# A change to a kernel

A Trainium2 kernel in Tile. Each change is traced through the code before it is run; then its result is given, and at the end why.

## The inputs

From the reference program:

~~~python
D_MODEL = 2048
BATCH = 1
SEQ = 256
DEPTH = 1
EPS = 1e-6
SSD_WIDTH = D_MODEL // 2
SSD_HEAD_DIM = 64
SSD_HEADS = SSD_WIDTH // SSD_HEAD_DIM
SSD_GROUPS = 2
SSD_STATE = 128
SSD_CONV = 4
SSD_CHUNK = 128
ATT_WIDTH = D_MODEL - SSD_WIDTH
ATT_HEAD_DIM = 128
ATT_HEADS = ATT_WIDTH // ATT_HEAD_DIM
ATT_KV_HEADS = 4
IDX_HEADS = 16
IDX_HEAD_DIM = 64
IDX_TOPK_MAX = 256
Q_BLOCK = 128
D_FF = 4 * D_MODEL
MIX_WIDTH = SSD_WIDTH + ATT_WIDTH
DT_COL_SCALE = 0.1
N_Z = SSD_WIDTH
N_BC = SSD_GROUPS * SSD_STATE
CONV_CH = SSD_WIDTH + 2 * N_BC
N_DT = SSD_HEADS
N_Q = ATT_HEADS * ATT_HEAD_DIM
N_KV = ATT_KV_HEADS * ATT_HEAD_DIM
N_QI = IDX_HEADS * IDX_HEAD_DIM
N_KI = IDX_HEAD_DIM
N_WI = IDX_HEADS
IN_SIZES = (N_Z, CONV_CH, N_DT, N_Q, N_KV, N_KV, N_QI, N_KI, N_WI)
IN_WIDTH = N_Z + CONV_CH + N_DT + N_Q + 2 * N_KV + N_QI + N_KI + N_WI
kernel_name = "hymba_ssd_dsa_hybrid"
_drawn_inputs = setup_inputs
def setup_inputs(seed: int = 0) -> dict:
    key = jax.random.key(seed)
    ks = jax.random.split(key, 20)
    f32 = jnp.float32
    nrm = lambda k, shape, s: jax.random.normal(k, shape, f32) * s
    gain = lambda k, shape: 1.0 + 0.02 * jax.random.normal(k, shape, f32)
    x = jax.random.normal(ks[0], (BATCH, SEQ, D_MODEL), f32)
    col_scale = jnp.ones((IN_WIDTH,), f32).at[N_Z + CONV_CH:N_Z + CONV_CH + N_DT].set(DT_COL_SCALE)
    w_in = nrm(ks[1], (DEPTH, D_MODEL, IN_WIDTH), D_MODEL ** -0.5) * col_scale
    conv_w = nrm(ks[2], (DEPTH, SSD_CONV, CONV_CH), SSD_CONV ** -0.5)
    conv_b = nrm(ks[3], (DEPTH, CONV_CH), 0.01)
    u = jax.random.uniform(ks[4], (DEPTH, SSD_HEADS), f32)
    dt0 = jnp.exp(u * (jnp.log(0.1) - jnp.log(0.001)) + jnp.log(0.001))
    dt_bias = dt0 + jnp.log(-jnp.expm1(-dt0))
    a_log = jnp.log(jax.random.uniform(ks[5], (DEPTH, SSD_HEADS), f32, 1.0, 16.0))
    d_skip = 1.0 + 0.1 * jax.random.normal(ks[6], (DEPTH, SSD_HEADS), f32)
    return {
        "x": x,
        "g_mix": gain(ks[7], (DEPTH, D_MODEL)),
        "w_in": w_in,
        "conv_w": conv_w,
        "conv_b": conv_b,
        "dt_bias": dt_bias,
        "a_log": a_log,
        "d_skip": d_skip,
        "g_ssd": gain(ks[8], (DEPTH, SSD_WIDTH)),
        "g_q": gain(ks[9], (DEPTH, ATT_HEAD_DIM)),
        "g_k": gain(ks[10], (DEPTH, ATT_HEAD_DIM)),
        "g_kidx": gain(ks[11], (DEPTH, IDX_HEAD_DIM)),
        "w_out": nrm(ks[12], (DEPTH, MIX_WIDTH, D_MODEL), MIX_WIDTH ** -0.5),
        "g_mlp": gain(ks[13], (DEPTH, D_MODEL)),
        "w_up": nrm(ks[14], (DEPTH, D_MODEL, D_FF), D_MODEL ** -0.5),
        "w_down": nrm(ks[15], (DEPTH, D_FF, D_MODEL), D_FF ** -0.5),
    }
def setup_inputs(seed=0):
    import zlib
    import numpy as np
    out = dict(_drawn_inputs(seed))
    spreads = {}
    factors = {'conv_b': 7.509, 'g_ssd': 4.752, 'g_q': 8.0, 'g_k': 8.0, 'g_kidx': 4.74, 'g_mlp': 3.415}
    for name, (base, spread) in spreads.items():
        noise = np.random.default_rng([zlib.crc32(name.encode()), seed]).standard_normal(out[name].shape)
        drawn = base * np.exp(spread * noise) if base else spread * noise
        out[name] = __import__('jax').numpy.asarray(drawn.astype(out[name].dtype))
    for name, factor in factors.items():
        out[name] = (out[name] * factor).astype(out[name].dtype)
    return out
~~~

## The kernel

This version passes the check below. Parts that the changes do not touch are left out, as marked.

~~~python
from contextlib import ExitStack
import numpy as np
import concourse.bass as bass
import concourse.tile as tile
from concourse import mybir
from concourse._compat import with_exitstack
F32 = mybir.dt.float32
F32R = mybir.dt.float32r
I32 = mybir.dt.int32
AF = mybir.ActivationFunctionType
OP = mybir.AluOpType
AX = mybir.AxisListType
P = 128
D = 2048
T = 256
NB = T // P
KT = D // P
DFF = 8192
EPS = 1e-6
NEG = -3.0e38
TAKEN = -3.4e38
MASKED = -1.0e30
TOPK = 64
HP = 600
WARM = 9
WB = 5
RB = 4
SPARE = 64
SHIFT = 16
SHIFT_W = 32
RUN = 4
STEP = 16
CUTS = {(0, 0): 320, (2, 1): 144, (4, 0): 160, (6, 1): 160, (8, 0): 160}
FIRST_W = 32
Z0, XBC0, DT0, Q0, K0, V0, QI0, KI0, WI0, END = (
    0, 1024, 2560, 2576, 3600, 4112, 4624, 5648, 5712, 5728)
M0W = 304
IN_BLOCKS = [
    ("k", [(K0, V0)]),
    ("m0", [(KI0, END), (DT0, Q0), (V0, V0 + 208)]),
    ("qi", [(QI0, KI0)]),
# ... lines 42 to 48 left out
PAIRED = ("qi", "xbc")
VC = {}
# ... lines 51 to 54 left out
NVC = _at
VR = {}
# ... lines 57 to 60 left out
NVR = _at
@with_exitstack
def hymba_kernel(ctx: ExitStack, tc: tile.TileContext, xn, xt, w_in, w_out, w_up, w_down, vcol, vrow, out):
    nc = tc.nc
    ctx.enter_context(tc.manual_schedule(engines={nc.tensor.engine}))
    keep = ctx.enter_context(tc.tile_pool(name="keep", bufs=1))
    wts = ctx.enter_context(tc.tile_pool(name="wts", bufs=1))
    small = ctx.enter_context(tc.tile_pool(name="small", bufs=2))
    ps = ctx.enter_context(tc.tile_pool(name="ps", bufs=4, space=bass.MemoryType.PSUM))
    mid_stack = ExitStack()
    mid = mid_stack.enter_context(tc.tile_pool(name="mid", bufs=1))
    u4 = dict(tag="u4", bufs=6)
    u2 = dict(tag="u2", bufs=6)
    Y = dict(k=20, q=8, cb=11, pv=3, gate0=10, gate1=7, res=3, rr=16, conv=9, sc=2, dec=3, y=3)
    tasks = []
    done = set()
    def advance(t):
        try:
            t[1] = next(t[0])
        except StopIteration:
            tasks.remove(t)
            done.add(t[2])
    def spawn(task, name):
        tasks.append([task, 0, name])
        advance(tasks[-1])
    def step():
        for t in list(tasks):
            if isinstance(t[1], int) and t[1] > 0:
                t[1] -= 1
            elif not isinstance(t[1], str) or t[1] in done:
                advance(t)
    def need(name):
        while name not in done:
            step()
    def vcp(name, i=0):
        return vc[:, VC[name] + i:VC[name] + i + 1]
    def operands(src, n, load=None, shift=0, parts=2):
        pitch = (n + 63) // 64 * 64
        with tc.high_priority(offset=HP):
            raw = wts.tile([P, parts, pitch], F32, name="raw", tag="raw", bufs=RB)
            both = wts.tile([P, 2 * parts * pitch + SPARE], F32R, name="w2", tag="w2", bufs=WB)
            hi, lo = (both[:, shift + i * parts * pitch:shift + (i + 1) * parts * pitch]
                      .rearrange("p (k c) -> p k c", k=parts)[:, :, :n] for i in range(2))
            src = src.rearrange("p (k c) -> p k c", k=parts)
            step = parts if load is None else 1
            for i in range(0, parts, step):
                s = slice(i, i + step)
                nc.sync.dma_start(raw[:, s, :n], src[:, s])
                if load is not None:
                    load()
                nc.scalar.copy(hi[:, s], raw[:, s, :n])
                nc.vector.tensor_tensor(lo[:, s], raw[:, s, :n], hi[:, s].bitcast(F32), op=OP.subtract)
        return hi, lo
    other = []
    def interrupted(kind):
        yes = any(o != kind for o in other)
        other.clear()
        return yes
    def mp(name):
        other.append(name)
        return ps.tile([P, 512], F32, name=name, tag="mid")
    def accumulator():
        return ps.tile([P, 512], F32, name="acc", tag="acc")
    def walk(a):
        return a.rearrange("p (c k i) -> p k c i", k=STEP // RUN, i=RUN)
    def product(src, n, left, load=None, tail=None, cuts={(0, 0): 320}):
        acc = [accumulator(), accumulator()]
        last = KT if tail is None else KT - 4
        if not interrupted("product") or n != 512:
            cuts = {}
        def part(kt, out, b, wh, wl, new=False):
            s = slice(b * P, (b + 1) * P)
            ah, al = left(kt)
            go = walk if out.shape[-1] == n else (lambda a: a)
            at = [0, cuts[kt, b], n] if (kt, b) in cuts else [0, out.shape[-1]]
            for i, j in zip(at, at[1:]):
                nc.tensor.matmul(go(out[:, i:j]), ah[:, s], go(wh[:, i:j]), start=(new or kt == 0) and i == 0, stop=False,
                                 skip_group_check=True)
            nc.tensor.matmul(go(out), al[:, s], go(wh), start=False, stop=False, skip_group_check=True)
            nc.tensor.matmul(go(out), ah[:, s], go(wl), start=False, stop=(kt == KT - 1), skip_group_check=True)
        kept = []
        for kt in range(KT):
            if kt % 2 == 0:
                hi, lo = operands(src[kt // 2], n, load, SHIFT)
            wh, wl = hi[:, kt % 2], lo[:, kt % 2]
            if kt < last:
                for b in range(NB):
                    part(kt, acc[b][:, :n], b, wh, wl)
            else:
                kept.append((kt, wh, wl))
            step()
        if tail is not None:
            for kt, wh, wl in kept:
                part(kt, acc[0], 0, wh, wl)
            tail(0, slice(0, n), acc[0], True)
            c = slice(0, n // 2)
            for kt, wh, wl in kept:
                part(kt, acc[1][:, c], 1, wh[:, c], wl[:, c])
            tail(1, c, acc[1][:, c], True)
            c = slice(n // 2, n)
            tail(1, c, acc[1][:, c], False)
            rest = mp("acc_t")[:, c]
            for i, (kt, wh, wl) in enumerate(kept):
                part(kt, rest, 1, wh[:, c], wl[:, c], i == 0)
            tail(1, c, rest, True)
        other.append("product")
        return acc
    def product_t(src, right):
        acc = accumulator().rearrange("p (c t) -> p c t", c=2)
        for i in range(4):
            hi, lo = operands(src[i], 1024, shift=SHIFT, parts=1)
            c = i % 2
            for k in range(8):
                kt = 8 * (i // 2) + k
                x = right(kt)
                s = slice(k * P, (k + 1) * P)
                todo = [(hi, 0, 0, T), (lo, 0, 0, T), (hi, 0, T, T)]
                if interrupted("narrow"):
                    todo[:1] = [(hi, 0, 0, P), (hi, P, P, T - P)]
                for j, (w, at, fr, n) in enumerate(todo):
                    nc.tensor.matmul(acc[:, c, at:at + n], w[:, 0, s], x[:, fr:fr + n], start=(i + k + j == 0),
                                     stop=(i >= 2 and k == 7 and j == len(todo) - 1), skip_group_check=True)
                if k % 4 == 3:
                    step()
        other.append("narrow")
        return acc
    def product_w(src, right):
        acc = [accumulator(), accumulator()]
        for i in range(4):
            hi, lo = operands(src[i], 1024, shift=SHIFT_W, parts=1)
            out = acc[i % 2]
            for k in range(8):
                x = right(8 * (i // 2) + k)
                s = slice(k * P, (k + 1) * P)
                todo = [(hi, 0, 2 * T), (lo, 0, T)]
                if interrupted("wide"):
                    todo[:1] = [(hi, 0, FIRST_W), (hi, FIRST_W, 2 * T - FIRST_W)]
                for j, (w, at, n) in enumerate(todo):
                    nc.tensor.matmul(walk(out[:, at:at + n]), w[:, 0, s], walk(x[:, at:at + n]),
                                     start=(i < 2 and k + j == 0), stop=(i >= 2 and k == 7 and j == len(todo) - 1),
                                     skip_group_check=True)
                if k % 4 == 3:
                    step()
        other.append("wide")
        return acc
    ones = keep.tile([P, P], F32, name="ones")
    nc.gpsimd.memset(ones, 1.0)
    warm = small.tile([P, 1], F32, name="warm")
    nc.scalar.activation(warm, ones[:, :1], AF.Exp)
    pt = ps.tile([P, 512], F32, name="ps_w", tag="mid")
    for i in range(WARM):
        nc.tensor.matmul(pt[:, :P], ones, ones, start=True, stop=True)
    vc = keep.tile([P, NVC], F32, name="vc")
    keep.tile([P, 48], F32, name="gap0")
    hx = keep.tile([P, KT, 2 * T], F32R, name="hx")
    keep.tile([P, 16], F32, name="gap1")
    room = keep.tile([P, 4096], F32, name="room", tag="xr")
    x_done = []
    n_done = []
    ss1 = keep.tile([P, NB, 4], F32, name="ss1")
    def load_x():
        kt = len(x_done)
        if kt % 2 == 0:
            x_done.append(mid.tile([P, 2, T], F32, name="xT", **u4))
            nc.sync.dma_start(x_done[-1], xt[:, kt:kt + 2, :])
        else:
            x_done.append(x_done[-1])
        xT = x_done[-1][:, kt % 2, :]
        if kt == 0:
            nc.scalar.dma_start(vc, vcol)
        nc.scalar.activation(hx[:, kt, :T], xT, AF.Copy, scale=vcp("g_mix", kt))
        nc.vector.scalar_tensor_tensor(hx[:, kt, T:], xT, vcp("g_mix", kt), hx[:, kt, :T].bitcast(F32),
                                       op0=OP.mult, op1=OP.subtract)
    def load_n():
        n_done.append(None)
        if len(n_done) % 2 == 0 and len(n_done) <= 8:
            j = len(n_done) // 2 - 1
            t = mid.tile([P, NB, 512], F32, name="xrow", **u4)
            nc.sync.dma_start(t, xn[:, :, 512 * j:512 * j + 512])
            for b in range(NB):
                nc.scalar.activation(t[:, b, :], t[:, b, :], AF.Square, accum_out=ss1[:, b, j:j + 1])
    def h_left(kt):
        return hx[:, kt, :T], hx[:, kt, T:]
    in_off = {}
    off = 0
    for name, cols in IN_BLOCKS:
        n = sum(b - a for a, b in cols)
        in_off[name] = (off, n)
        off += n * D
    def in_block(name, load=None):
        o, n = in_off[name]
        src = w_in[o:o + n * D].rearrange("(g p c) -> g p c", g=8, p=P)
        return product(src, n, h_left, load)
    def in_pair(name, i):
        o = in_off[name][0] + i * 256 * D
        return product_t(w_in[o:o + 256 * D].rearrange("(h p c) -> h p c", h=4, p=P), lambda kt: hx[:, kt, :])
    first_of_all = tc.high_priority()
    first_of_all.__enter__()
    jp = keep.tile([P, P], I32, name="jp")
    nc.gpsimd.iota(jp, pattern=[[1, P]], base=0, channel_multiplier=-1)
    ident = keep.tile([P, P], F32, name="ident")
    nc.vector.tensor_scalar(ident, jp, 0.0, None, op0=OP.is_equal)
    le = keep.tile([P, P], F32, name="le")
    nc.vector.tensor_scalar(le, jp, 0.0, None, op0=OP.is_ge)
    gt = keep.tile([P, P], F32, name="gt")
    nc.vector.tensor_scalar(gt, jp, 0.0, None, op0=OP.is_lt)
    gtr = keep.tile([P, P], F32R, name="gtr")
    nc.vector.tensor_copy(gtr, gt)
    neg = keep.tile([P, T], F32, name="neg")
# ... lines 270 to 272 left out
    def rsqrt(dst, src, scale, name, v=nc.vector):
        shape = list(src.shape)
        h = small.tile(shape, F32, name=f"rx_{name}", tag="rx")
        v.tensor_scalar(h, src, 0.5 * scale, 0.5 * EPS, op0=OP.mult, op1=OP.add)
        y = small.tile(shape, I32, name=f"ry_{name}", tag="ry")
        v.tensor_scalar(y, h.bitcast(I32), -0.5, float(0x5F3759DF - (1 << 22) - (1 << 31)), op0=OP.mult, op1=OP.add)
        yf = y.bitcast(F32)
        t = small.tile(shape, F32, name=f"rt_{name}", tag="rt")
        for it in range(3):
            v.tensor_tensor(t, yf, yf, op=OP.mult)
            v.tensor_tensor(t, t, h, op=OP.mult)
            v.tensor_scalar(t, t, 1.5, None, op0=OP.subtract)
            v.tensor_tensor(dst if it == 2 else yf, t, yf, op=OP.mult)
    rstd = keep.tile([P, NB], F32, name="rstd")
    rrow = mid.tile([P, T], F32, name="rrow")
    vr = keep.tile([P, 48], F32, name="vr")
    def stats():
        nc.sync.dma_start(vr, vrow)
        sst1 = small.tile([P, NB], F32, name="sst1", tag="sst1")
        nc.vector.tensor_reduce(out=sst1, in_=ss1, axis=AX.X, op=OP.add)
        rsqrt(rstd, sst1, 1.0 / D, "x", nc.vector)
        done.add("rstd")
        dg = mid.tile([P, NB, P], F32, name="dg", **u2)
        for b in range(NB):
            nc.vector.tensor_scalar(dg[:, b, :], ident, rstd[:, b:b + 1], None, op0=OP.mult)
        yield Y["rr"]
        pt = mp("ps_r")
        for b in range(NB):
            nc.tensor.matmul(pt[:, b * P:(b + 1) * P], ones, dg[:, b, :], start=True, stop=True)
        nc.scalar.copy(rrow, pt[:, :T])
    def evac(dst, src, b):
        nc.scalar.activation(dst, src, AF.Copy, scale=rstd[:, b:b + 1])
    xdt = room[:, :2048].rearrange("p (c x) -> p c x", c=NB)
    v = room[:, 2048:3072].rearrange("p (c x) -> p c x", c=NB)
    kT = room[:, 3072:].rearrange("p (h k) -> p h k", h=4)
    def transposes(src, n, name):
        pt = mp(f"pt_{name}")
        for i in range(n):
            nc.tensor.transpose(pt[:, i * P:(i + 1) * P], src[:, i * P:(i + 1) * P], ident)
        return pt
    def head_norm(acc, dst, gain, name):
        if name[0] != "k":
            yield "rstd"
        s4 = small.tile([P, NB, 4], F32, name="s4", tag="s4")
        r4 = small.tile([P, NB, 4], F32, name="r4", tag="r4")
        src = []
        for b in range(NB):
            t = mid.tile([P, 512], F32, name="qn", **u2)
            src.append(t)
            if name[0] == "k":
                nc.scalar.copy(t, acc[b])
            else:
                evac(t, acc[b], b)
            sq = mid.tile([P, 512], F32, name="sq", **u2)
            nc.scalar.activation(sq, t, AF.Square)
            nc.vector.tensor_reduce(out=s4[:, b, :], in_=sq.rearrange("p (h d) -> p h d", h=4), axis=AX.X, op=OP.add)
        if name[0] == "k":
            yield "rstd"
# ... lines 331 to 335 left out
        for b in range(NB):
            s3 = src[b].rearrange("p (h d) -> p h d", h=4)
            nc.vector.tensor_tensor(s3, s3, r4[:, b, :, None].to_broadcast([P, 4, P]), op=OP.mult)
        yield Y[name[0]]
        for b in range(NB):
            p = transposes(src[b], 4, name)
            nc.scalar.activation(dst[b], p.rearrange("p (h t) -> p h t", h=4), AF.Copy, scale=gain)
            yield 0
    sm = [mid.tile([P, 96], F32, name=f"sm{b}") for b in range(NB)]
    kss = keep.tile([P, NB], F32, name="kss")
    krs = keep.tile([P, NB], F32, name="krs")
    kih = mid.tile([P, T], F32R, name="kih")
    kil = mid.tile([P, 2, T], F32R, name="kil")
    qis = []
    wis = mid.tile([P, NB, 16], F32, name="wis")
    def index_keys():
        for b in range(NB):
            j = small.tile([P, 64], F32, name="kj", tag="kj")
# ... lines 354 to 356 left out
        for b in range(NB):
            kd.append(mid.tile([P, 2, 64], F32, name=f"kd{b}", **u2))
# ... lines 359 to 371 left out
    def index_queries(acc):
        st = mid.tile([P, 4, T], F32R, name="qis", **u4)
        qis.append(st)
        s4 = st.rearrange("p (c r) t -> p c r t", r=2)
        for i in range(2):
            s, o = slice(64 * i, 64 * i + 64), slice(64 - 64 * i, 128 - 64 * i)
            nc.scalar.copy(s4[s, :, i, :], acc[s])
            nc.vector.tensor_tensor(s4[o, :, i, :], acc[s], s4[s, :, i, :].bitcast(F32), op=OP.subtract)
    def row(n, w=16):
        return vr[:, VR[n]:VR[n] + w]
    dt = mid.tile([P, NB, 16], F32, name="dt")
    adt = mid.tile([P, NB, 16], F32, name="adt")
    adh = mid.tile([P, NB, 16], F32R, name="adh")
    adl = mid.tile([P, NB, 16], F32R, name="adl")
    dst_ = mid.tile([P, 16], F32, name="dstate")
    eac = mid.tile([P, 16], F32, name="eac")
    def rates():
        ea = mid.tile([P, 16], F32, name="ea")
        nc.scalar.activation(ea, row("a_log"), AF.Exp)
        e = mid.tile([P, NB, 16], F32, name="sp_e")
        for b in range(NB):
            nc.vector.tensor_tensor(dt[:, b, :], sm[b][:, 80:96], row("dt_bias"), op=OP.add)
        na = mid.tile([P, NB, 16], F32, name="sp_a")
        nc.vector.scalar_tensor_tensor(na, dt, -1.0, dt, op0=OP.mult, op1=OP.max)
        nc.scalar.activation(e, na, AF.Exp, scale=-1.0)
        s = mid.tile([P, NB, 16], F32, name="sp_s")
# ... lines 398 to 400 left out
        u = mid.tile([P, NB, 16], F32, name="sp_u")
        nc.vector.tensor_tensor(u, s, s, op=OP.mult)
        pl = mid.tile([P, NB, 16], F32, name="sp_p")
# ... lines 404 to 419 left out
    amask = mid.tile([P, NB, T], F32, name="amask")
    def choose(b):
        nk = (b + 1) * P
        sc = mid.tile([P, T], F32, name=f"sc{b}", tag="sc", bufs=2)
        first = True
        for g in range(4):
# ... lines 426 to 430 left out
            for r in range(2):
                rl = mid.tile([P, 2, T], F32, name="rl", **u2)
# ... lines 433 to 441 left out
        for it in range(TOPK // 8):
            m8 = small.tile([P, 8], F32, name="m8", tag="m8")
# ... lines 444 to 448 left out
    def index():
        yield "index_keys"
        yield 5
        yield from choose(0)
        yield from choose(1)
    xs = mid.tile([P, NB, 1024], F32, name="xs")
    bc = mid.tile([P, 4, T], F32, name="bc")
    hd = lambda t: t.rearrange("p (h d) -> p h d", d=64)
    def conv(acc, i):
        pad = mid.tile([P, 2, T + 3], F32, name="pad", tag="pad", bufs=2)
        nc.gpsimd.memset(pad[:, :, :3], 0.0)
        nc.vector.tensor_tensor(pad[:, :, 3:], acc, rrow[:, None, :].to_broadcast([P, 2, T]), op=OP.mult)
        o = mid.tile([P, 2, T], F32, name="xc", **u2) if i < 4 else bc[:, 2 * (i - 4):2 * (i - 4) + 2, :]
# ... lines 462 to 479 left out
    bn = mid.tile([P, T], F32, name="bn")
    cbm = mid.tile([P, NB, 2, P], F32, name="cbm")
    def inputs():
        yield "conv3"
        xdd[0] = mid.tile([P, 1024], F32, name="xdd", **u4)
        nc.vector.tensor_tensor(hd(xdd[0]), hd(xdt[:, 0, :]), dst_[:, :, None].to_broadcast([P, 16, 64]), op=OP.mult)
    def states():
# ... lines 487 to 501 left out
        state = mid.tile([P, 1024], F32, name="state", **u4)
# ... lines 503 to 508 left out
    def ssd(c, g):
        m = []
        for q in range(2):
            h0 = 8 * g + 4 * q
            vvs = []
            for a in (adh, adl):
                vvs.append(mid.tile([P, 4, P], F32R, name="vv", tag="vv", bufs=4))
# ... lines 516 to 521 left out
            mt = mid.tile([P, 4, P], F32, name="mt", **u2)
# ... lines 523 to 531 left out
        half = xs[:, c, 512 * g:512 * g + 512]
        nc.vector.tensor_tensor(half, half, pt, op=OP.add)
        if c == 1:
            pt = mp("ps_yo")
            nc.tensor.matmul(pt, bc[:, 2 + g, P:], xdd[1][:, 512 * g:512 * g + 512], start=True, stop=True)
            t = mid.tile([P, 512], F32, name="yo", **u2)
# ... lines 538 to 540 left out
    def ssd_all():
        yield "states"
        yield 2
        for g in range(2):
            for c in range(NB):
                yield from ssd(c, g)
            done.add(f"ssd{g}")
    yah = mid.tile([P, 8, T], F32R, name="yah")
    yal = mid.tile([P, 8, T], F32R, name="yal")
    def split(hi, lo, k0, b, pt):
        p3 = pt.rearrange("p (k t) -> p k t", k=4)
        s = slice(b * P, (b + 1) * P)
        nc.scalar.copy(hi[:, k0:k0 + 4, s], p3)
        nc.vector.tensor_tensor(lo[:, k0:k0 + 4, s], p3, hi[:, k0:k0 + 4, s].bitcast(F32), op=OP.subtract)
    def attend(hp, b, qT):
        nk = (b + 1) * P
        L = mid.tile([P, 4, T], F32, name=f"L{b}", **u4)
        mx = small.tile([P, 4], F32, name="mx", tag="mx")
        sm4 = small.tile([P, 4], F32, name="sm4", tag="sm4")
        for r in range(2):
            pt = mp(f"ps_l{b}").rearrange("p (r k) -> p r k", r=2)
            for i in range(2):
                nc.tensor.matmul(pt[:, i, :nk], qT[:, 2 * r + i, :], kT[:, 2 * hp + r, :nk], start=True, stop=True)
            nc.vector.scalar_tensor_tensor(L[:, 2 * r:2 * r + 2, :nk], pt[:, :, :nk], float(P) ** -0.5,
                                           amask[:, b, None, :nk].to_broadcast([P, 2, nk]),
                                           op0=OP.mult, op1=OP.add)
        nc.vector.tensor_reduce(out=mx, in_=L[:, :, :nk], axis=AX.X, op=OP.max)
        nc.vector.tensor_scalar(mx, mx, -1.0, None, op0=OP.mult)
        for h in range(4):
# ... lines 570 to 575 left out
        for kb in range(b + 1):
            t = mid.tile([P, 512], F32, name=f"pT{b}{kb}", **u2)
            pt = mp(f"ps_pt{b}")
            for i in range(4):
                nc.tensor.transpose(pt[:, i * P:(i + 1) * P], L[:, i, kb * P:(kb + 1) * P], ident)
            nc.scalar.copy(t, pt)
            pT.append(t)
        yield Y["pv"]
        pt = mp(f"ps_o{b}")
        for r in range(2):
            hk = 2 * hp + r
            for kb in range(b + 1):
                nc.tensor.matmul(pt[:, r * T:(r + 1) * T], v[:, kb, hk * P:(hk + 1) * P],
                                 pT[kb][:, r * T:(r + 1) * T], start=(kb == 0), stop=(kb == b))
        split(yah, yal, 4 * hp, b, pt)
    def attention(hp, acc):
        q = [mid.tile([P, 4, P], F32, name=f"qT{hp}{b}", tag="qT", bufs=3) for b in range(NB)]
        yield from head_norm(acc, q, vcp("g_q"), f"q{hp}")
        yield "k"
        yield "index"
        yield 2
        for b in (1, 0):
            spawn(attend(hp, b, q[b]), f"att{hp}{b}")
            yield 3
    def split_rows(rows, hi, lo, k0, gain):
        for k in range(0, 4, 2):
            pt = mp("ps_sr").rearrange("p (k t) -> p k t", k=2)
            for i in range(2):
                for b in range(NB):
                    nc.tensor.transpose(pt[:, i, b * P:(b + 1) * P], rows[b][:, (k + i) * P:(k + i + 1) * P], ident)
            for i in range(2):
                kt = k0 + k + i
                nc.scalar.activation(hi[:, kt, :], pt[:, i, :], AF.Copy, scale=gain(kt))
                nc.vector.scalar_tensor_tensor(lo[:, kt, :], pt[:, i, :], gain(kt), hi[:, kt, :].bitcast(F32),
                                               op0=OP.mult, op1=OP.subtract)
            yield 0
    ys = {}
    def gate(g, acc):
        s2 = small.tile([P, NB], F32, name="s2", tag="s2")
        r2 = small.tile([P, NB], F32, name="r2", tag="r2")
        zs = []
        for b in range(NB):
            zs.append(mid.tile([P, 512], F32, name="zs", **u2))
# ... lines 619 to 621 left out
        for b in range(NB):
            nc.vector.tensor_tensor(rows[b], rows[b], zs[b], op=OP.mult)
            j = mid.tile([P, 512], F32, name="zj", **u2)
            nc.scalar.activation(j, rows[b], AF.Square, accum_out=s2[:, b:b + 1])
        rsqrt(r2, s2, 1.0 / 512, f"z{g}", nc.vector)
        hi = mid.tile([P, 4, T], F32R, name="ysh", **u4)
        lo = mid.tile([P, 4, T], F32R, name="ysl", **u4)
        ys[g] = hi, lo
        for b in range(NB):
            nc.scalar.activation(rows[b], rows[b], AF.Copy, scale=r2[:, b:b + 1])
        yield Y[f"gate{g}"]
        yield from split_rows(rows, hi, lo, 0, lambda kt: vcp("g_ssd", 4 * g + kt))
    xr = []
    x2x = []
    def run():
        acc = in_block("k", load_x)
        spawn(head_norm(acc, [kT[:, :, b * P:(b + 1) * P] for b in range(NB)], vcp("g_k"), "k"), "k")
        acc = in_block("m0", load_n)
# ... lines 640 to 654 left out
        acc = in_block("m1")
# ... lines 656 to 666 left out
        xr = keep.tile([P, NB, D], F32, name="xr", tag="xr")
        for j in range(4):
            nc.sync.dma_start(xr[:, :, 512 * j:512 * j + 512], xn[:, :, 512 * j:512 * j + 512])
        def y_left(kt):
            if kt < 8:
                return yah[:, kt, :], yal[:, kt, :]
            need(f"gate{kt // 4 - 2}")
            hi, lo = ys[kt // 4 - 2]
            return hi[:, kt % 4, :], lo[:, kt % 4, :]
        ss2 = keep.tile([P, NB, 4], F32, name="ss2")
        box = []
        def residual(j, acc):
            rows = [xr[:, b, 512 * j:512 * j + 512] for b in range(NB)]
            for b in range(NB):
                nc.vector.tensor_tensor(rows[b], rows[b], acc[b], op=OP.add)
            yield Y["res"] if j < 3 else 1
            if not box:
                box.append(keep.tile([P, KT, 2 * T], F32R, name="x2x", tag="hx"))
            yield from split_rows(rows, box[0][:, :, :T], box[0][:, :, T:], 4 * j, lambda kt: vcp("g_mlp", kt))
            for b in range(NB):
                junk = mid.tile([P, 512], F32, name="junk2", **u2)
                nc.scalar.activation(junk, rows[b], AF.Square, accum_out=ss2[:, b, j:j + 1])
        for j in range(4):
            spawn(residual(j, product(w_out[j], 512, y_left)), f"res{j}")
        return xr, box, ss2
    xr, box, ss2 = run()
    def x2(kt):
        if kt >= KT - 4:
            need("res3")
        return box[0][:, kt, :]
    first = product_w(w_up[0], x2)
    while tasks:
        step()
    sst = keep.tile([P, NB], F32, name="sst")
    rs2 = keep.tile([P, NB], F32, name="rs2")
    rs4 = keep.tile([P, NB], F32, name="rs4")
    nc.vector.tensor_reduce(out=sst, in_=ss2, axis=AX.X, op=OP.add)
    rsqrt(rs2, sst, 1.0 / D, "x2")
    nc.vector.tensor_tensor(rs4, rs2, rs2, op=OP.mult)
    mid_stack.close()
    mlp = ctx.enter_context(tc.tile_pool(name="mlp", bufs=2))
    def up(q):
        uh = mlp.tile([P, KT, T], F32R, name="uh")
        ul = mlp.tile([P, KT, T], F32R, name="ul")
        for j in range(8):
            r = mlp.tile([P, 2, T], F32, name="r")
            for c, acc in enumerate(first if q + j == 0 else product_w(w_up[8 * q + j], x2)):
                nc.scalar.copy(r[:, c], acc[:, T:])
                nc.vector.tensor_tensor(r[:, c], r[:, c], acc[:, :T], op=OP.add)
            nc.vector.scalar_tensor_tensor(r, r, 0.0, r, op0=OP.max, op1=OP.mult)
            s = slice(2 * j, 2 * j + 2)
            nc.scalar.copy(uh[:, s, :], r)
            nc.vector.tensor_tensor(ul[:, s, :], r, uh[:, s, :].bitcast(F32), op=OP.subtract)
        return uh, ul
    def down(q, u):
        for j in range(4):
            def add(b, c, acc, store):
                c = slice(512 * j + c.start, 512 * j + c.stop)
                nc.vector.scalar_tensor_tensor(xr[:, b, c], acc, rs4[:, b:b + 1], xr[:, b, c], op0=OP.mult, op1=OP.add)
                if q == 3 and store:
                    nc.sync.dma_start(out[b * P:(b + 1) * P, c], xr[:, b, c])
            end = q == 3 and j == 3
            acc = product(w_down[4 * q + j], 512, lambda kt: (u[0][:, kt, :], u[1][:, kt, :]), tail=add if end else None,
                          cuts=CUTS)
            for b in range(0 if end else NB):
                add(b, slice(0, 512), acc[b], True)
    u = [up(0)]
    for q in range(1, 4):
        u.append(up(q))
        down(q - 1, u[q - 1])
    down(3, u[3])
def _tiles(w, n):
    m = w.shape[1] // n
    return np.ascontiguousarray(w.reshape(8, 2, P, m, n).transpose(3, 0, 2, 1, 4)).reshape(m, 8, P, 2 * n)
def _pairs(w):
    m = w.shape[1] // 256
    return np.ascontiguousarray(w.reshape(2, 8, P, m, 2, P).transpose(3, 0, 4, 2, 1, 5)).reshape(m, 4, P, 1024)
def kernel(x, g_mix, w_in, conv_w, conv_b, dt_bias, a_log, d_skip, g_ssd, g_q, g_k, g_kidx, w_out, g_mlp,
           w_up, w_down):
    import concourse.bacc as bacc
    from concourse.bass_utils import run_bass_kernel_spmd as run
    a = {k: np.asarray(v) for k, v in locals().items() if k in _NAMES}
    x2 = a["x"].reshape(T, D)
    wi = a["w_in"][0]
    wo = a["w_out"][0]
    order = np.r_[1024:2048, 0:1024]
    wd = a["w_down"][0]
    arrays = {
        "xn": np.ascontiguousarray(x2.reshape(NB, P, D).transpose(1, 0, 2)),
        "xt": np.ascontiguousarray(x2.T.reshape(KT, P, T).transpose(1, 0, 2)),
        "w_in": np.concatenate([
            (_pairs(wi[:, cols[0][0]:cols[0][1]]) if name in PAIRED else
             _tiles(np.concatenate([wi[:, s:e] for s, e in cols], axis=1), sum(e - s for s, e in cols))).ravel()
            for name, cols in IN_BLOCKS]),
        "w_out": _tiles(wo[order], 512),
        "w_up": _pairs(a["w_up"][0]),
        "w_down": np.concatenate([_tiles(wd[q * D:(q + 1) * D], 512) for q in range(4)]),
        "vcol": np.ascontiguousarray(np.concatenate([
            a["g_mix"][0].reshape(16, P), a["conv_w"][0].reshape(48, P), a["conv_b"][0].reshape(12, P),
            a["g_ssd"][0].reshape(8, P), a["g_mlp"][0].reshape(16, P), a["g_q"], a["g_k"], np.concatenate([a["g_kidx"], a["g_kidx"]], axis=1)]).T),
        "vrow": np.ascontiguousarray(np.broadcast_to(np.concatenate([
            a["dt_bias"][0], a["a_log"][0], a["d_skip"][0]]), (P, NVR))),
    }
    nc = bacc.Bacc("TRN2", target_bir_lowering=False, num_devices=1)
    args = {k: nc.dram_tensor(f"in_{k}", v.shape, F32, kind="ExternalInput").ap() for k, v in arrays.items()}
    out = nc.dram_tensor("out_y", (T, D), F32, kind="ExternalOutput").ap()
    with tile.TileContext(nc) as tc:
        hymba_kernel(tc, out=out, **args)
    r = run(nc, [{f"in_{k}": v for k, v in arrays.items()}], core_ids=[0])
    return r.results[0]["out_y"].reshape(1, T, D)
_NAMES = ("x", "g_mix", "w_in", "conv_w", "conv_b", "dt_bias", "a_log", "d_skip", "g_ssd", "g_q", "g_k", "g_kidx",
          "w_out", "g_mlp", "w_up", "w_down")
~~~

## The check

Each version is built for the chip and then run in the instruction-level simulator with its race detector on. The run must end, and the outputs must be finite and agree with the reference within bounds. A version can fail by a data race, a semaphore race, a deadlock, NaN or inf, wrong values, a read of memory that it has not written, or a refusal by the build. The simulator fills memory that was never written with NaN and refuses most reads of bytes that still belong to an earlier tile. Tile gives a tile its slot at its first write; tiles of one tag take their slots in the order in which the code first writes them, while other ready work may be reordered; a deadlock over slots is found when the kernel is built.

## Change 1, to the kernel above

~~~diff
--- before.py
+++ after.py
@@ -30,8 +30,12 @@
 SHIFT_W = 32
 RUN = 4
 STEP = 16
-CUTS = {(0, 0): 320, (2, 1): 144, (4, 0): 160, (6, 1): 160, (8, 0): 160}
+CUTS = {0: 320, 5: 144, 8: 160, 13: 160, 16: 160}
 FIRST_W = 32
+PARTS = (0, 11, 22, 32)
+SEVEN = {2, 4, 6}
+A11, A21, A12, A22 = range(4)
+S3, S1, S2, S4 = 1, 4, 5, 6
 Z0, XBC0, DT0, Q0, K0, V0, QI0, KI0, WI0, END = (
     0, 1024, 2560, 2576, 3600, 4112, 4624, 5648, 5712, 5728)
 M0W = 304
@@ -119,52 +123,33 @@
     def mp(name):
         other.append(name)
         return ps.tile([P, 512], F32, name=name, tag="mid")
-    def accumulator():
-        return ps.tile([P, 512], F32, name="acc", tag="acc")
+    def accumulator(tag="acc"):
+        return ps.tile([P, 512], F32, name="acc", tag=tag)
     def walk(a):
         return a.rearrange("p (c k i) -> p k c i", k=STEP // RUN, i=RUN)
-    def product(src, n, left, load=None, tail=None, cuts={(0, 0): 320}):
+    def product(src, n, left, load=None):
         acc = [accumulator(), accumulator()]
-        last = KT if tail is None else KT - 4
-        if not interrupted("product") or n != 512:
-            cuts = {}
-        def part(kt, out, b, wh, wl, new=False):
-            s = slice(b * P, (b + 1) * P)
-            ah, al = left(kt)
-            go = walk if out.shape[-1] == n else (lambda a: a)
-            at = [0, cuts[kt, b], n] if (kt, b) in cuts else [0, out.shape[-1]]
-            for i, j in zip(at, at[1:]):
-                nc.tensor.matmul(go(out[:, i:j]), ah[:, s], go(wh[:, i:j]), start=(new or kt == 0) and i == 0, stop=False,
-                                 skip_group_check=True)
-            nc.tensor.matmul(go(out), al[:, s], go(wh), start=False, stop=False, skip_group_check=True)
-            nc.tensor.matmul(go(out), ah[:, s], go(wl), start=False, stop=(kt == KT - 1), skip_group_check=True)
-        kept = []
+        cut = interrupted("product") and n == 512
         for kt in range(KT):
             if kt % 2 == 0:
                 hi, lo = operands(src[kt // 2], n, load, SHIFT)
             wh, wl = hi[:, kt % 2], lo[:, kt % 2]
-            if kt < last:
-                for b in range(NB):
-                    part(kt, acc[b][:, :n], b, wh, wl)
-            else:
-                kept.append((kt, wh, wl))
+            ah, al = left(kt)
+            for b in range(NB):
+                s = slice(b * P, (b + 1) * P)
+                three(acc[b][:, :n], ah[:, s], al[:, s], wh, wl, kt == 0, kt == KT - 1,
+                      320 if cut and kt == b == 0 else None)
             step()
-        if tail is not None:
-            for kt, wh, wl in kept:
-                part(kt, acc[0], 0, wh, wl)
-            tail(0, slice(0, n), acc[0], True)
-            c = slice(0, n // 2)
-            for kt, wh, wl in kept:
-                part(kt, acc[1][:, c], 1, wh[:, c], wl[:, c])
-            tail(1, c, acc[1][:, c], True)
-            c = slice(n // 2, n)
-            tail(1, c, acc[1][:, c], False)
-            rest = mp("acc_t")[:, c]
-            for i, (kt, wh, wl) in enumerate(kept):
-                part(kt, rest, 1, wh[:, c], wl[:, c], i == 0)
-            tail(1, c, rest, True)
         other.append("product")
         return acc
+    def three(out, ah, al, wh, wl, first, last, cut=None):
+        go = walk if out.shape[-1] != 256 else (lambda a: a)
+        at = [0, cut, out.shape[-1]] if cut else [0, out.shape[-1]]
+        for i, j in zip(at, at[1:]):
+            nc.tensor.matmul(go(out[:, i:j]), ah, go(wh[:, i:j]), start=first and i == 0, stop=False,
+                             skip_group_check=True)
+        nc.tensor.matmul(go(out), al, go(wh), start=False, stop=False, skip_group_check=True)
+        nc.tensor.matmul(go(out), ah, go(wl), start=False, stop=last, skip_group_check=True)
     def product_t(src, right):
         acc = accumulator().rearrange("p (c t) -> p c t", c=2)
         for i in range(4):
@@ -184,8 +169,8 @@
                     step()
         other.append("narrow")
         return acc
-    def product_w(src, right):
-        acc = [accumulator(), accumulator()]
+    def product_w(src, right, tag="acc"):
+        acc = [accumulator(tag), accumulator(tag)]
         for i in range(4):
             hi, lo = operands(src[i], 1024, shift=SHIFT_W, parts=1)
             out = acc[i % 2]
@@ -705,39 +690,141 @@
     nc.vector.tensor_tensor(rs4, rs2, rs2, op=OP.mult)
     mid_stack.close()
     mlp = ctx.enter_context(tc.tile_pool(name="mlp", bufs=2))
-    def up(q):
-        uh = mlp.tile([P, KT, T], F32R, name="uh")
-        ul = mlp.tile([P, KT, T], F32R, name="ul")
-        for j in range(8):
-            r = mlp.tile([P, 2, T], F32, name="r")
-            for c, acc in enumerate(first if q + j == 0 else product_w(w_up[8 * q + j], x2)):
+    def up(h, tag):
+        u = []
+        for j in range(PARTS[h + 1] - PARTS[h]):
+            n = 7 if j in SEVEN else 4
+            full = mlp.tile([P, 7, P], F32, name="r")
+            r = full[:, :4].rearrange("p (c b) t -> p c (b t)", c=2)
+            for c, acc in enumerate(first if h + j == 0 else product_w(w_up[PARTS[h] + j], x2, tag)):
                 nc.scalar.copy(r[:, c], acc[:, T:])
                 nc.vector.tensor_tensor(r[:, c], r[:, c], acc[:, :T], op=OP.add)
             nc.vector.scalar_tensor_tensor(r, r, 0.0, r, op0=OP.max, op1=OP.mult)
-            s = slice(2 * j, 2 * j + 2)
-            nc.scalar.copy(uh[:, s, :], r)
-            nc.vector.tensor_tensor(ul[:, s, :], r, uh[:, s, :].bitcast(F32), op=OP.subtract)
-        return uh, ul
-    def down(q, u):
-        for j in range(4):
-            def add(b, c, acc, store):
-                c = slice(512 * j + c.start, 512 * j + c.stop)
-                nc.vector.scalar_tensor_tensor(xr[:, b, c], acc, rs4[:, b:b + 1], xr[:, b, c], op0=OP.mult, op1=OP.add)
-                if q == 3 and store:
+            if n == 7:
+                for o, x, y, op in ((S1, A21, A22, OP.add), (S2, S1, A11, OP.subtract), (S3, A11, A21, OP.subtract),
+                                    (S4, A12, S2, OP.subtract)):
+                    nc.vector.tensor_tensor(full[:, o], full[:, x], full[:, y], op=op)
+            shape = [P, 7 if j in SEVEN else 4, P]
+            uh = mlp.tile(shape, F32R, name="uh", tag=f"uh{j}", bufs=1)
+            ul = mlp.tile(shape, F32R, name="ul", tag=f"ul{j}", bufs=1)
+            nc.scalar.copy(uh[:, :n], full[:, :n])
+            nc.vector.tensor_tensor(ul[:, :n], full[:, :n], uh[:, :n].bitcast(F32), op=OP.subtract)
+            u.append((uh, ul))
+        return u
+    def weights(j, g, seven):
+        if not seven:
+            ops = [operands(w_down[2 * j + c, g], 512, shift=SHIFT) for c in range(2)]
+            return [[(ops[c][0][:, k], ops[c][1][:, k]) for c in range(2)] for k in range(2)]
+        with tc.high_priority(offset=HP):
+            raws = []
+            for c in range(2):
+                raws.append(wts.tile([P, 2, 512], F32, name="raw", tag="raw", bufs=RB))
+                nc.sync.dma_start(raws[c], w_down[2 * j + c, g].rearrange("p (k c) -> p k c", k=2))
+            both = mlp.tile([P, 2 * 3 * 512 + SPARE], F32R, name="wt")
+            th, tl = (both[:, SHIFT + i * 1536:SHIFT + (i + 1) * 1536].rearrange("p (k c) -> p k c", k=3) for i in range(2))
+            t = mlp.tile([P, 3, 512], F32, name="t", bufs=1)
+            nc.gpsimd.tensor_tensor(t[:, 0], raws[1][:, 1], raws[1][:, 0], op=OP.subtract)
+            nc.gpsimd.tensor_tensor(raws[1][:, 0], raws[1][:, 0], raws[0][:, 0], op=OP.subtract)
+            nc.gpsimd.tensor_tensor(t[:, 1], raws[1][:, 1], raws[1][:, 0], op=OP.subtract)
+            nc.gpsimd.tensor_tensor(t[:, 2], raws[0][:, 1], t[:, 1], op=OP.subtract)
+            ops = []
+            for raw in raws:
+                w2 = wts.tile([P, 2 * 2 * 512 + SPARE], F32R, name="w2", tag="w2", bufs=WB)
+                hi, lo = (w2[:, SHIFT + i * 1024:SHIFT + (i + 1) * 1024].rearrange("p (k c) -> p k c", k=2) for i in range(2))
+                nc.scalar.copy(hi, raw)
+                nc.vector.tensor_tensor(lo, raw, hi.bitcast(F32), op=OP.subtract)
+                ops.append((hi, lo))
+            nc.scalar.copy(th, t)
+            nc.vector.tensor_tensor(tl, t, th.bitcast(F32), op=OP.subtract)
+        pick = lambda o, k: (o[0][:, k], o[1][:, k])
+        (b11, b21), (t1, b22) = ([pick(o, k) for k in range(2)] for o in ops)
+        t3, t2, t4 = (pick((th, tl), k) for k in range(3))
+        return b11, b21, b22, t1, t2, t3, t4
+    def down(h, u, tags):
+        pairs = len(u)
+        marked = SEVEN
+        for j in range(2):
+            end = h == 2 and j == 1
+            outs = [accumulator(tags[j]) for _ in range(4)]
+            acc = [outs[:2], outs[2:]]
+            cut = CUTS if interrupted("down") else {}
+            count = [0]
+            def go(out, left, slot, w, first, last=False):
+                three(out, left[0][:, slot], left[1][:, slot], *w, first, last, cut.get(count[0]))
+                count[0] += 1
+            def add(b, c, src, store=False):
+                c = slice(1024 * j + c.start, 1024 * j + c.stop)
+                nc.vector.scalar_tensor_tensor(xr[:, b, c], src, rs4[:, b:b + 1], xr[:, b, c], op0=OP.mult, op1=OP.add)
+                if store:
                     nc.sync.dma_start(out[b * P:(b + 1) * P, c], xr[:, b, c])
-            end = q == 3 and j == 3
-            acc = product(w_down[4 * q + j], 512, lambda kt: (u[0][:, kt, :], u[1][:, kt, :]), tail=add if end else None,
-                          cuts=CUTS)
-            for b in range(0 if end else NB):
-                add(b, slice(0, 512), acc[b], True)
-    u = [up(0)]
-    for q in range(1, 4):
-        u.append(up(q))
-        down(q - 1, u[q - 1])
-    down(3, u[3])
+            half = [slice(0, 512), slice(512, 1024)]
+            ps7 = None
+            kept = []
+            for g in range(pairs):
+                seven = g in marked
+                w = weights(j, PARTS[h] + g, seven)
+                if seven:
+                    b11, b21, b22, t1, t2, t3, t4 = w
+                    new = ps7 is None
+                    if new:
+                        ps7 = [accumulator(tags[1 - j]) for _ in range(4)]
+                    p1, p5, p6, p7 = ps7
+                    done = g == max(marked)
+                    go(p1, u[g], A11, b11, new, done)
+                    go(acc[0][0], u[g], A12, b21, False)
+                    go(acc[0][1], u[g], S4, b22, False)
+                    go(p5, u[g], S1, t1, new, done)
+                    go(p7, u[g], S3, t3, new, done)
+                    go(p6, u[g], S2, t2, new, done)
+                    go(acc[1][0], u[g], A22, t4, False)
+                    if done:
+                        s1 = mlp.tile([P, 512], F32, name="s1", bufs=1)
+                        nc.scalar.copy(s1, p1)
+                        add(0, half[0], p1)
+                        nc.vector.tensor_tensor(s1, s1, p6, op=OP.add)
+                        s2 = mlp.tile([P, 512], F32, name="s2", bufs=1)
+                        nc.vector.tensor_tensor(s2, s1, p7, op=OP.add)
+                        add(1, half[0], s2)
+                        nc.vector.tensor_tensor(s1, s1, p5, op=OP.add)
+                        add(0, half[1], s1)
+                        nc.vector.tensor_tensor(s2, s2, p5, op=OP.add)
+                        add(1, half[1], s2)
+                elif end and g >= pairs - 2:
+                    kept.append((u[g], w))
+                else:
+                    for k in range(2):
+                        for c in range(2):
+                            for b in range(NB):
+                                go(acc[b][c], u[g], 2 * k + b, w[k][c], g + k == 0, g == pairs - 1 and k == 1)
+            if not end:
+                for c in range(2):
+                    for b in range(NB):
+                        add(b, half[c], acc[b][c])
+                other.append("down")
+                continue
+            for b, c in ((0, 0), (1, 0), (0, 1)):
+                for left, w in kept:
+                    for k in range(2):
+                        go(acc[b][c], left, 2 * k + b, w[k][c], False, left is u[-1] and k == 1)
+                add(b, half[c], acc[b][c], True)
+            c = slice(0, 256)
+            for left, w in kept:
+                for k in range(2):
+                    go(acc[1][1][:, c], left, 2 * k + 1, [x[:, c] for x in w[k][1]], False, left is u[-1] and k == 1)
+            add(1, slice(512, 768), acc[1][1][:, c], True)
+            c = slice(256, 512)
+            add(1, slice(768, 1024), acc[1][1][:, c])
+            rest = accumulator(tags[0])[:, c]
+            for i, (left, w) in enumerate(kept):
+                for k in range(2):
+                    go(rest, left, 2 * k + 1, [x[:, c] for x in w[k][1]], i + k == 0, left is u[-1] and k == 1)
+            add(1, slice(768, 1024), rest, True)
+    for h, (tag, tags) in enumerate((("acc", ("mid", "acc")), ("mid", ("acc", "mid")), ("acc", ("mid", "acc")))):
+        down(h, up(h, tag), tags)
 def _tiles(w, n):
     m = w.shape[1] // n
-    return np.ascontiguousarray(w.reshape(8, 2, P, m, n).transpose(3, 0, 2, 1, 4)).reshape(m, 8, P, 2 * n)
+    g = w.shape[0] // 256
+    return np.ascontiguousarray(w.reshape(g, 2, P, m, n).transpose(3, 0, 2, 1, 4)).reshape(m, g, P, 2 * n)
 def _pairs(w):
     m = w.shape[1] // 256
     return np.ascontiguousarray(w.reshape(2, 8, P, m, 2, P).transpose(3, 0, 4, 2, 1, 5)).reshape(m, 4, P, 1024)
@@ -760,7 +847,7 @@
             for name, cols in IN_BLOCKS]),
         "w_out": _tiles(wo[order], 512),
         "w_up": _pairs(a["w_up"][0]),
-        "w_down": np.concatenate([_tiles(wd[q * D:(q + 1) * D], 512) for q in range(4)]),
+        "w_down": _tiles(wd, 512),
         "vcol": np.ascontiguousarray(np.concatenate([
             a["g_mix"][0].reshape(16, P), a["conv_w"][0].reshape(48, P), a["conv_b"][0].reshape(12, P),
             a["g_ssd"][0].reshape(8, P), a["g_mlp"][0].reshape(16, P), a["g_q"], a["g_k"], np.concatenate([a["g_kidx"], a["g_kidx"]], axis=1)]).T),
~~~

### Trace

1. The diff, in order.
   - Constants: `CUTS` is rekeyed by a running count of `go` calls; `PARTS`, `SEVEN` and slot names for a Winograd seven-product scheme are added.
   - `accumulator(tag)` can draw from either PSUM tag, "acc" or "mid", four banks each.
   - `product` loses `tail` and `cuts`; its inner body moves to `three`. `product_w` gains `tag`.
   - `up` runs in parts of 11, 11 and 10 blocks; tiles `uh{j}`/`ul{j}` have bufs=1, and `r` is [P,7,P].
   - `weights` is new: `raw`, `w2`, `wt`, `t`, with gpsimd subtractions.
   - `down` is rewritten: four `outs` banks, four `ps7` banks, sums `s1`/`s2`, and output DMAs inside `add`.
   - `_tiles` and the host `w_down` become a (4, 32, P, 1024) layout.

2. Host layout. For `w_down`, g = 8192/256 = 32, so the array is (4, 32, 128, 1024), and `w_down[2 * j + c, g]` is [P,1024] with j ≤ 1, c ≤ 1 and g ≤ 31. The last index is PARTS[2]+9 = 31. `w_out` and the `w_in` blocks have 2048 rows, g = 8, as before. The indices are in range.

3. Left-side slots. `r` groups `(c b)`, so slot = 2c+b: 0 is A11, 1 is A21, 2 is A12, 3 is A22, which matches `range(4)`. The updates run full[4]=A21+A22 (S1), full[5]=S1−A11 (S2), full[1]=A11−A21 (S3, in place and after S1 used A21), full[6]=A12−S2 (S4). Each slot is written before it is read. For n=4 only slots 0 to 3 are copied, so the unwritten slots 4 to 6 are never touched.

4. Right side. raws[0] holds B11, B21; raws[1] holds B12, B22. t[0]=B22−B12 (T3) reads B12 before it is overwritten with B12−B11 (T1). t[1]=B22−T1 (T2) and t[2]=B21−T2 (T4). Unpacking gives (b11,b21), (t1,b22) and t3,t2,t4 in slot order. The gpsimd operands are all SBUF, which that engine may access, and each partition's data stays on its own core.

5. Are the recombinations right? C11 = P1 + A12·B21: `acc[0][0]` plus `add(0, half[0], p1)`. s1=P1+P6; s2=s1+P7 goes to C21 with A22·T4 in `acc[1][0]`. s1+P5 goes to C12 with S4·B22 in `acc[0][1]`. s2+P5 goes to C22. With T4 = B21−T2 the sign of P4 is plus, as coded. The algebra holds.

6. Accumulation flags. Each of `outs` and `ps7` is its own bank. `outs` start at g=0, k=0, and pair 0 is not in SEVEN. `ps7` start at g=2 and stop at g=6. The skill's PSUM page says a `first_mm` clears the bits of the whole bank, so in a cut product only the first piece has start, and the second piece overwrites columns whose bits were just cleared. Count 16 is the first `p1` matmul (8+8 go calls precede it); its cut of 160 leaves 352, both multiples of 16 as `walk` needs. 320/192 and 144/368 also divide by 16.

7. PSUM slots. h=0: `up` uses acc; down j=0 has outs in mid and ps7 in acc; j=1 has outs in acc, freed by the adds at g=6 of j=0, and ps7 in mid, freed by the adds that end j=0. `up(1)` uses mid, freed at g=6 of j=1. h=1 swaps the tags, and h=2 equals h=0. In the final block `rest` takes a mid slot after the ps7 readers. Every bank waited for has its readers earlier in program order, so no cycle appears.

8. w2 slots. The final `kept` holds two pairs of two w2 tiles, 4 of WB=5, and no later load is needed. `uh{j}` at bufs=1 is rewritten in `up(h+1)`, after all of `down(h)`. No deadlock.

9. SBUF space, bytes per partition. mlp: uh+ul = 2·(3·3584+8·2048) = 54272; r 7168; wt 25088; t 6144; s1+s2 4096; together 96768. wts: 4·4096 + 5·8448 = 58624. keep, as printed: ones 512, vc 416, gaps 192+64, hx 32768, room/xr 16384, ss1 32, five masks 2560, neg 1024, rstd 32, vr 192, kss/krs 64, ss2 32, sst/rs2/rs4 96; total 54368. small, as printed: 2·(12·32+256) = 1280. The sum is 211040 against about 208 KiB (about 212,800), leaving about 1,800. Tiles in left-out lines could use some of that; the printed lines fit.

10. DVE operands. The adds take one PSUM input plus SBUF (`xr`, `s1`, `s2`), and a VectorE instruction may take one tensor from PSUM. `s1` copied by ACT and `p1` read by DVE share a bank, which Tile serializes.

11. Output stores. Old code: `if q == 3 and store`, called with `add(b, slice(0, 512), acc[b], True)` for every j, so all four column blocks of the last quarter were stored. New code: `def add(b, c, src, store=False)` and `if store:`. Which calls pass True, and for which j? The calls inside `done` pass nothing. The block `if not end:` calls `add(b, half[c], acc[b][c])`, also with nothing. The True calls all follow that block's `continue`, so they run only when `end = h == 2 and j == 1`.

12. Running the last part by hand: h=2, j=0 gives end False. Columns 0..1023 of `xr` get their final sums, then `continue`; no DMA is issued. h=2, j=1: `c = slice(1024 * j + ...)` gives columns 1024..1535 for both b, 1536..2047 for b=0, and 1536..1791 then 1792..2047 for b=1. The stores cover 1024..2047 for both row blocks. Does any other printed line write `out`? The only `dma_start(out[...` is in `add`. Columns 0..1023 of `out_y` are never written on any path, so they keep the fill of unwritten memory, which the simulator makes NaN.

13. Weighing. The algebra, flags, slots and indices close; the space is tight but fits on the printed lines. The missing store for j=0 of the last part is certain on every schedule and is not a build matter or a race: half of the output stays at its initial NaN. The forecast is a run that ends with non-finite output; finite wrong values would follow only if the output buffer began as zeros.

Verdict before the run: it produces NaN or inf (chance of passing: 4 in 100).

### Result

The version produced NaN or inf.

~~~text
output 0 (1, 256, 2048): relative error nan (under 2e-2 is asked for); farthest at (0, 0, 0): nan for 5.970187664031982; 262144 of 524288 elements are not finite
~~~

## Trying a fix

Steps 11 and 12 found this fault. The message's 262144 non-finite elements are 256 rows times 1024 columns, and (0, 0, 0) lies among the columns of j=0. The `add` under `if not end:` must store when h is 2, since it finishes those columns.

~~~diff
--- before.py
+++ after.py
@@ -800,5 +800,5 @@
                 for c in range(2):
                     for b in range(NB):
-                        add(b, half[c], acc[b][c])
+                        add(b, half[c], acc[b][c], h == 2)
                 other.append("down")
                 continue
~~~

With h=2 only j=0 reaches the patched call, after the sums at g=6, so four stores of 128 by 512 cover columns 0 to 1023 once, each after its last addition. No tile is added and nothing writes those columns of `xr` later. The nan hid any wrong value in the half that was already stored; the algebra of steps 3 to 5 speaks against one. Chance of passing: 93 in 100.

The patched version passed the check.

The run confirms that the four stores close the fault and that the half already stored holds correct values within the bounds; the forecast's worry over values hidden by the NaN came to nothing. The patched version was not run on a chip. The patch cures the fault: it issues the missing DMAs, adds no ordering of its own and keeps the whole change. The printed lines show no other store to mend.

## Why change 1 failed

The rule is from the task's check: the simulator fills memory that was never written with NaN, so an output column that no DMA stores stays non-finite however right its sum in `xr` is. Before the change, `add(b, slice(0, 512), acc[b], True)` and the `tail` calls together stored each column block of the last quarter.

A chip would be harmed too (not run): by the code, half of the result is never stored, so it returns whatever the output buffer held.

The trace in hindsight. The forecast before the run was right, and by the real cause, in steps 11 and 12.

Step 11 errs in "called with `add(b, slice(0, 512), acc[b], True)` for every j": for the last quarter's `j == 3`, `range(0 if end else NB)` is empty and `tail=add` makes those stores. Step 10 errs in "`s1` copied by ACT and `p1` read by DVE share a bank": `s1` is an SBUF tile, and both engines read `p1`'s bank. Its "The adds take one PSUM input" does not fit the calls of `add` on `s1` and `s2`, whose inputs all lie in SBUF; the limit of one tensor from PSUM is kept all the same. Among the keys of `CUTS`, step 6's account of a cut product fits only counts 0 and 16: at counts 5, 8 and 13 `first` is false, so neither piece has start and both accumulate.

Step 9's total of 211040 recounts correctly, but it rests on printed lines only. The patched version's pass settles that the space, slots, flags and recombination satisfy the check.

To carry over. When a change rewrites code that stores the output, list the calls that still store and add up the output columns they cover against the whole output, including paths that leave by `continue`. A store flag that becomes a default argument is one way to lose a store.
